# A change to a kernel

A Trainium2 kernel in Tile. Each change is traced through the code before it is run; then its result is given, and at the end why.

## The inputs

From the reference program:

~~~python
D_MODEL = 1024
BATCH = 1
SEQ = 1024
DEPTH = 2
DEC_BATCH = 8
DEC_SEQ = 8
PAST_LEN = 1024
PAGE_SIZE = 128
N_META = 16
CONV_WIDTH = 4
CHUNK = 64
BLOCK = 128
FRONT_PAD = BLOCK - N_META
DN_HEADS = 4
DN_DK = 128
DN_DV = 128
DN_QK = DN_HEADS * DN_DK
DN_V = DN_HEADS * DN_DV
DN_CONV = 2 * DN_QK + DN_V
SSM_HEADS = 4
SSM_HEADDIM = 64
SSM_GROUPS = 2
SSM_STATE = 128
SSM_INNER = SSM_HEADS * SSM_HEADDIM
SSM_BC = SSM_GROUPS * SSM_STATE
SSM_CONV = SSM_INNER + 2 * SSM_BC
SWA_Q_HEADS = 4
SWA_KV_HEADS = 2
SWA_HEAD_DIM = 64
SWA_Q = SWA_Q_HEADS * SWA_HEAD_DIM
SWA_KV = SWA_KV_HEADS * SWA_HEAD_DIM
WINDOW = 128
ROPE_THETA = 10000.0
D_MIX = DN_V + SSM_INNER + SWA_Q
D_FF = -(-8 * D_MODEL // (3 * 256)) * 256
IN_WIDTHS = (DN_CONV, DN_V, DN_HEADS, DN_HEADS, SSM_CONV, SSM_INNER, SSM_HEADS, SWA_Q, SWA_KV, SWA_KV)
D_IN = sum(IN_WIDTHS)
kernel_name = "hymba_style_deltanet_ssd_swa_decoder_step"
~~~

The reference program's inputs, by name, type and shape:

~~~text
x_prompt: float32 [1, 1024, 1024]
x_sample: float32 [8, 8, 1024]
state_dn: float32 [2, 8, 4, 128, 128]
state_dn_conv: float32 [2, 8, 3, 1536]
state_ssm: float32 [2, 8, 4, 64, 128]
state_ssm_conv: float32 [2, 8, 3, 768]
cache_swa_k: float32 [2, 8, 128, 2, 64]
cache_swa_v: float32 [2, 8, 128, 2, 64]
meta_tokens: float32 [16, 1024]
w_in: float32 [2, 1024, 3596]
dn_conv_w: float32 [2, 4, 1536]
dn_a_log: float32 [2, 4]
dn_dt_bias: float32 [2, 4]
dn_norm_w: float32 [2, 128]
ssm_conv_w: float32 [2, 4, 768]
ssm_conv_b: float32 [2, 768]
ssm_a_log: float32 [2, 4]
ssm_dt_bias: float32 [2, 4]
ssm_d: float32 [2, 4]
ssm_norm_w: float32 [2, 256]
swa_sinks: float32 [2, 4]
w_out: float32 [2, 1024, 1024]
g_pre_mix: float32 [2, 1024]
g_post_mix: float32 [2, 1024]
g_pre_ffn: float32 [2, 1024]
g_post_ffn: float32 [2, 1024]
w_ffn_in: float32 [2, 1024, 5632]
w_ffn_out: float32 [2, 2816, 1024]
~~~

## The kernel

This version passes the check below. Parts that the changes do not touch are left out, as marked.

~~~python
from contextlib import ExitStack
import numpy as np
import concourse.bass as bass
import concourse.tile as tile
from concourse import mybir
F32 = mybir.dt.float32
F16 = mybir.dt.float16
I32 = mybir.dt.int32
AF = mybir.ActivationFunctionType
ALU = mybir.AluOpType
AX = mybir.AxisListType
PSUM = bass.MemoryType.PSUM
DRAM = bass.MemoryType.DRAM
DEPTH = 2
NT = 9
NTOK = 1104
D = 1024
NF = 22
WS = 128.0
XS = 4.0
DS = 1.0 / (WS * XS)
GROUPS = ((0, 384), (384, 384), (768, 336))
RW = 1131
HT = NTOK // 2
CH = ((0, 256), (256, 296))
HB = ((0, 512), (1696, 1184))
HS = 0.5 * DS * DS * XS
NPL = 3
NPT = 3
EPS = 1e-6
def tsz(i):
    return 128 if i < 8 else 80
def const_arrays():
# ... lines 34 to 66 left out
    pos = np.concatenate([ar(1024), 1024 + np.tile(ar(8), 8), 1024 + ar(16), np.zeros(48, int)]).astype(f)
# ... lines 68 to 71 left out
    sn = np.concatenate([-sn, sn], 1).reshape(9, 128, 64).transpose(1, 0, 2).reshape(128, 576)
    csa = {"cs": cs, "swam": swam, "swt": swt}
    csb = {"sn": sn, "sws": sws.reshape(128, 384), "kva": kva}
    h = np.float16
    c16 = {"ident": np.eye(128, dtype=h)}
    for s in range(7):
        m = np.eye(128, dtype=h)
        i, jj = j[:, None], j[None, :]
        m = m - ((i >> (s + 1) == jj >> (s + 1)) & ((i >> s) & 1 == 1) & ((jj >> s) & 1 == 0)).astype(h)
        c16[f"m{s}"] = m
        if s == 0:
            c16["m0t"] = np.ascontiguousarray(m.T)
    def pack(d):
        off, o = {}, 0
        for n, a in d.items():
            off[n] = (o, a.shape[1])
            o += a.shape[1]
        return np.ascontiguousarray(np.concatenate(list(d.values()), 1)), off
    return pack(c32), pack(csa), pack(csb), pack(c16)
(C32, O32), (CSA, OSA), (CSB, OSB), (C16, O16) = const_arrays()
OSW = {n: (k,) + v for k, o in enumerate((OSA, OSB)) for n, v in o.items()}
IN_TILES = [c + h * 128 for h in range(4) for c in (0, 512, 1024, 1536)] + [2056 + t * 128 for t in range(6)]
NG = 23
NOW = -1.0
class Plan:
    HOP = {"T": 200.0, "V": 150.0, "S": 170.0, "G": 140.0, "D": 900.0}
    RATE = {"V": (1.04, 90.0), "S": (0.85, 55.0), "G": (2.1, 60.0)}
    def __init__(self):
        self.clk = dict.fromkeys("TVSGD", 0.0)
        self.wr = {}
        self.done = {}
        self.banks, self.start, self.acc = {}, {}, {}
        self.tasks = []
        self.last = 0.0
    @staticmethod
    def box(a):
        row, pn = a.ap[0]
        lo = a.offset % row if row else a.offset
        p0 = a.offset // row if row else 0
        hi = lo + 1 + sum((n - 1) * s for s, n in list(a.ap)[1:])
        b = 2 if a.dtype == F16 else 4
        return p0, p0 + pn, lo * b, hi * b
    def bank(self, tag):
        return min(self.acc.get(t, 0.0) for t in self.banks[tag]) if tag in self.banks else 0.0
    def take(self, tag, n, tile):
        b = self.banks.setdefault(tag, [""] * n)
        k = min(range(n), key=lambda k: self.acc.get(b[k], 0.0))
        name = tile.tensor.name
        self.start[name] = self.acc.get(b[k], 0.0)
        b[k] = name
        self.acc[name] = self.start[name]
    def note(self, k, name, out, ins, acc):
        t = max(self.clk[k], self.start.pop(out.tensor.name, 0.0))
        for a in ins:
            if a.space == DRAM:
                continue
            p0, p1, lo, hi = self.box(a)
            for q0, q1, l, h, w in self.wr.get(a.tensor.name, ()):
                if q0 < p1 and p0 < q1 and l < hi and lo < h:
                    t = max(t, w)
        n = 1
        for s in out.shape[1:]:
            n *= s
        if k == "T":
            if name == "transpose":
                n = ins[0].shape[0]
                c = n * (0.42 if ins[0].dtype == F16 else 0.84)
            else:
                c = n * (0.42 if ins[0].dtype == F16 else 1.68)
            e = t + c + 3
            self.clk[k] = e
        elif k == "D":
            b = out.shape[0] * n * 4
            self.clk[k] = t + 60 + b / 200.0
            e = t + 1500 + b / 200.0
        else:
            if name == "tensor_reduce":
                n = 1
                for s in ins[0].shape[1:]:
                    n *= s
            r, f = self.RATE[k]
            e = t + r * n + f
            if k == "S" and ins[0].dtype == F32 and ins[0].space != PSUM:
                e += 60
            if acc:
                e += 65
            self.clk[k] = e
        for a in [out] + ins:
            if a.tensor.name in self.acc:
                self.acc[a.tensor.name] = max(self.acc[a.tensor.name], e + self.HOP[k])
        if k != "D" or out.space != DRAM:
            for o in [out] + acc:
                if o.space == DRAM:
                    continue
                b = self.box(o)
                L = self.wr.setdefault(o.tensor.name, [])
                L[:] = [x for x in L if not (b[0] <= x[0] and x[1] <= b[1] and b[2] <= x[2] and x[3] <= b[3])]
                L.append(b + (e + self.HOP[k],))
            self.last = max(self.last, e + self.HOP[k])
    def engine(self, eng, k):
        plan = self
        class E:
            def __getattr__(self, name):
                f = getattr(eng, name)
                def call(*a, **kw):
                    r = f(*a, **kw)
                    aps = [x for x in list(a) + [v for n, v in kw.items() if n not in ("out", "accum_out")]
                           if isinstance(x, bass.AP)]
                    out = kw.get("out")
                    if out is None:
                        out, aps = aps[0], aps[1:]
                    plan.note(k, name, out, aps, [kw["accum_out"]] if "accum_out" in kw else [])
                    return r
                return call
        return E()
    def mark(self, *keys):
        for key in keys:
            self.done[key] = self.last
    def add(self, prio, gen):
        self.tasks.append([prio, 0.0, None, gen])
        self.tasks.sort(key=lambda x: x[0])
    def run(self, *until):
        done = self.done
        while not until or any(k not in done for k in until):
            now = self.clk["T"]
            best = None
            for x in self.tasks:
                w = x[2]
                ready = x[1]
                if type(w) is str:
                    ready = max(ready, self.bank(w))
                elif w is not None:
                    if callable(w):
                        if not w():
                            continue
                    else:
                        if any(k not in done for k in w):
                            continue
                        ready = x[1] = max([x[1]] + [done[k] for k in w])
                    x[2] = None
                if ready <= now + 30:
                    best = x
                    break
                if best is None or ready < first:
                    best, first = x, ready
            if best is None:
                if not until:
                    return
                raise RuntimeError("nothing can go on before " + str(until))
            self.last = now
            try:
                r = next(best[3])
            except StopIteration:
                self.tasks.remove(best)
                continue
            best[1], best[2] = self.last, None
            if r == NOW:
                best[1] = 0.0
            elif type(r) is str:
                best[1], best[2] = 0.0, r
            elif type(r) is float:
                best[1] = max(self.last, r)
            elif r is not None:
                best[2] = r
def build(tc, A, depth=DEPTH):
    nc = tc.nc
    P = Plan()
    V, S, G, T, DQ = (P.engine(e, k) for e, k in ((nc.vector, "V"), (nc.scalar, "S"), (nc.gpsimd, "G"),
                                                 (nc.tensor, "T"), (nc.sync, "D")))
    dma = DQ.dma_start
    mark, done = P.mark, P.done
    es = ExitStack()
    def pool(name, bufs=1, space=None, stack=es, **k):
        if space is not None:
            k["space"] = space
        if stack is not es:
            k["reuse_waits"] = "tile"
        return stack.enter_context(tc.tile_pool(name=name, bufs=bufs, **k))
    def act(out, in_, func=AF.Copy, **k):
        S.activation(out=out, in_=in_, func=func, **k)
    def stt(out, a, s, b, op0, op1):
        V.scalar_tensor_tensor(out, a, s, b, op0=op0, op1=op1)
    def tt(out, a, b, op):
        n = 1
        for x in out.shape[1:]:
            n *= x
        t = {k: max(P.clk[k], P.clk["T"]) + P.RATE[k][0] * n for k in "VG"}
        (V if t["V"] <= t["G"] else G).tensor_tensor(out, a, b, op=op)
    def vts(out, a, s1, s2=None, op0=ALU.mult, op1=None):
        if op1 is None:
            V.tensor_scalar(out, a, s1, s2, op0=op0)
        else:
            V.tensor_scalar(out, a, s1, s2, op0=op0, op1=op1)
    MUL, ADD, SUB, MAX = ALU.mult, ALU.add, ALU.subtract, ALU.max
    cpool = pool("const")
    lpool = pool("layer", 2)
    rawp = pool("raw", 2)
    wp = pool("w", 3)
    xnp = pool("xn")
    sm = pool("small", 2)
    abp = pool("ab", 2)
    bigp = pool("big", NG)
    psd = pool("psd", 2, PSUM)
    psm = pool("psm", 1, PSUM)
    drp = pool("dram", 1, DRAM)
    c32 = cpool.tile(list(C32.shape), F32, name="c32")
    c16 = cpool.tile(list(C16.shape), F16, name="c16")
    def K32(n):
        o, w = O32[n]
        return c32[:, o:o + w]
    def K16(n):
        o, w = O16[n]
        return c16[:, o:o + w]
    ident, U, U8, ONES, OB8, SEGM = (K32(n) for n in ("ident", "u", "u8", "ones", "ob8", "segm"))
    id16 = K16("ident")
    zd = drp.tile([depth, NTOK, 256], F32, name="zd")
    od = drp.tile([depth, NT, 128, D], F32, name="od")
    md = drp.tile([depth, NT, 128, 768], F32, name="md")
    xd = [drp.tile([NTOK, D], F32, name=f"xd{i}") for i in range(2 * depth)]
    def PS(tag):
        n = {"tr": 1, "inv": 2, "ch": 1, "o": 2}[tag]
        t = psm.tile([128, 512], F32, tag=tag, bufs=n, name="ps_" + tag)
        P.take(tag, n, t)
        return t
    def v4(p):
        return p.rearrange("p (a c) -> p a c", a=4)
    alt = [0]
    def pd(wide=False):
        if wide:
            alt[0] += 1
            k = alt[0] // 2 % 3
            if k:
                return PS("o" if k == 1 else "inv")
        return psd.tile([128, 512], F32, tag="d", name="pd")
    live = [0]
    def room(n):
        return lambda: live[0] + n <= NG
    def hold(n=1):
        live[0] += n
        assert live[0] <= NG, live[0]
    def free(n=1):
        live[0] -= n
    def big(shape, dt, name):
        return bigp.tile(shape, dt, tag="g", name=name)
    def later(key, fn, n=0):
        def g():
            yield (key,)
            fn()
            free(n)
            mark((key, "st"))
        P.add(0, g())
    wfree = {"w": 3, "w2": 0, "f": 0, "raw": 2}
    w2p = [None]
    slab = {}
    queue = []
    def want(key, src, n, where):
        queue.append((key, src, n, where))
    took, split = [0], [0]
    seven = [False]
    def load7(my, key, src):
        r = []
        seven[0] = True
        for z in range(2):
            yield lambda: wfree["raw"] > 0
            wfree["raw"] -= 1
            r.append(rawp.tile([128, 1024], F32, tag="raw", name="raw"))
            dma(r[z], src[z])
        seven[0] = False
        (a, b), (c, d) = ((t[:, :512], t[:, 512:]) for t in r)
        yield None
        for k in range(4):
# ... lines 343 to 345 left out
            w = (w2p[0] if where == "w2" else wp).tile([128, 2, 1024], F16, tag=where, name="wsp")
            def put(o, x):
                yield P.clk["V"]
                act(w[:, o, :512], x, scale=WS)
                stt(w[:, o, 512:], x, WS, w[:, o, :512], MUL, SUB)
# ... lines 351 to 371 left out
    def loader():
        while True:
# ... lines 374 to 381 left out
                continue
            wfree["raw"] -= 1
            raw = rawp.tile([128, 1024], F32, tag="raw", name="raw")[:, :n]
            dma(raw, src)
            yield None
            def avail():
                if split[0] != my:
                    return False
                if where == "f":
                    return ("ffn", key[1]) in done and wfree["w2"] + wfree["w"] + wfree["f"] > 0
                if where == "w":
                    return wfree["w"] > 0
                return live[0] < NG and (where == "g" or where in done)
            yield avail
            yield P.clk["V"]
            if where == "f":
                where = "w2" if wfree["w2"] else "w" if wfree["w"] else "f"
            elif where != "w":
                where = "g"
            if where == "g":
                hold()
            else:
                wfree[where] -= 1
            split[0] += 1
            pl, tag = {"g": (bigp, "g"), "f": (bigp, "g"), "w": (wp, "w"), "w2": (w2p[0], "w2")}[where]
            w = pl.tile([128, 2, n], F16, tag=tag, name="wsp")
            act(w[:, 0, :n], raw, scale=WS)
            stt(w[:, 1, :n], raw, WS, w[:, 0, :n], MUL, SUB)
            wfree["raw"] += 1
            slab[key] = (w, where)
            mark(key)
            yield NOW
    def drop(key):
        w, where = slab.pop(key)
        if where == "g":
            free()
        else:
            wfree[where] += 1
    def first_load(s):
        key = ("wA", 0, s)
        hold(2)
        raw = big([128, 1024], F32, "raw")
        dma(raw, A["wtA"][0, s].rearrange("p a b -> p (a b)"))
        yield None
        w = big([128, 2, 1024], F16, "wsp")
        act(w[:, 0], raw, scale=WS)
        stt(w[:, 1], raw, WS, w[:, 0], MUL, SUB)
        slab[key] = (w, "g")
        yield None
        free()
        mark(key)
    def rsqrt(x, C, n, mul, add, tag):
        a = sm.tile([128, n], F32, tag="rq_a" + tag, name="rqa")[:C]
        y = sm.tile([128, n], F32, tag="rq_y" + tag, name="rqy")[:C]
        t = sm.tile([128, n], F32, tag="rq_t" + tag, name="rqt")[:C]
        vts(a, x, mul, add, MUL, ADD)
        yi = y.bitcast(I32)
        vts(yi, a.bitcast(I32), 1, None, ALU.logical_shift_right)
        vts(yi, yi, -1, 0x5F3759DF, MUL, ADD)
        if n == 1:
            b = sm.tile([128, n], F32, tag="rq_b" + tag, name="rqb")[:C]
            vts(b, a, -0.5)
        yield None
        for _ in range(3):
            if n == 1:
                stt(t, y, y, b, MUL, MUL)
            else:
                V.tensor_tensor(t, y, y, op=MUL)
                stt(t, t, -0.5, a, MUL, MUL)
            stt(y, t, 1.5, y, ADD, MUL)
            yield None
        return y
    def squares(x, C, i, dst, ss, halves=False):
        z, c = 2, 64
        o = dst[:C, :, :, i * 128:i * 128 + 64]
        if halves:
            o = dst[:C, :, :, at2(i):at2(i) + 64]
            if i == 8:
                z, c = 4, 32
                o = dst[:C].rearrange("p k z (s c) -> p k (z s) c", s=2)[:, :, :, 512:544]
        act(o, x[:C].rearrange("p (a z c) -> p a z c", a=8, z=z), AF.Square, accum_out=ss[:C])
    def at2(i):
        return i % 2 * HT + i // 2 * 128
    def norm_t(xt, C, i, gb, dst, xs, tag, halves=False):
        ss = sm.tile([128, 1], F32, tag="ss" + tag, name="ss")
        squares(xt, C, i, dst, ss, halves)
        yield None
        r = yield from rsqrt(ss[:C], C, 1, 1.0 / (D * XS * XS), EPS / (XS * XS), tag)
        stt(xs[:C], xt[:C], r, gb[:C], MUL, MUL)
        yield None
        for hf in range(2):
            yield "tr" if hf == 0 else "ch"
            p = v4(PS("tr" if hf == 0 else "ch"))
            for a in range(4):
                T.transpose(p[:, a, :C], xs[:C, (hf * 4 + a) * 128:(hf * 4 + a + 1) * 128], ident[:C, :C])
            hi, lo = (dst[:, hf * 4:hf * 4 + 4, z] for z in range(2))
            pc = p[:, :, :C]
            if halves and i == 8:
                hi, lo = (t.rearrange("p k (s c) -> p k s c", s=2)[:, :, :, 512:] for t in (hi, lo))
                pc = pc.rearrange("p k (s c) -> p k s c", s=2)
            else:
                o = at2(i) if halves else i * 128
                hi, lo = (t[:, :, o:o + C] for t in (hi, lo))
            act(hi, pc)
            V.tensor_tensor(lo, pc, hi, op=SUB)
            yield NOW if hf == 0 else None
    def post_norm(C, gb, xt, m, i, dst, halves=False):
        ss = sm.tile([128, 1], F32, tag="ss2", name="ss2")
        squares(m, C, i, dst, ss, halves)
        yield None
        tt(m[:C], m[:C], gb[:C], MUL)
        r = yield from rsqrt(ss[:C], C, 1, 1.0 / D, EPS, "p")
        stt(xt[:C], m[:C], r, xt[:C], MUL, ADD)
        yield None
    def mm3(out, wh, wl, xh, xl, first, last):
        T.matmul(out, lhsT=wh, rhs=xh, start=first, stop=False)
        T.matmul(out, lhsT=wh, rhs=xl, start=False, stop=False)
        T.matmul(out, lhsT=wl, rhs=xh, start=False, stop=last)
    def mm3x(out, xh, xl, wh, wl, first, last):
        T.matmul(out, lhsT=xh, rhs=wh, start=first, stop=False)
        T.matmul(out, lhsT=xh, rhs=wl, start=False, stop=False)
        T.matmul(out, lhsT=xl, rhs=wh, start=False, stop=last)
    def dense_ws(p, w, xn, g):
        g0, gn = g
        for kt in range(8):
            mm3(p[:, :gn], w[:, 0, kt * 128:(kt + 1) * 128], w[:, 1, kt * 128:(kt + 1) * 128],
                xn[:, kt, 0, g0:g0 + gn], xn[:, kt, 1, g0:g0 + gn], kt == 0, kt == 7)
            if kt < 7:
                yield NOW
    def dense_tok(p, X, ws, i, n, kts=range(8)):
        C = tsz(i)
        for kt in kts:
            if ws[kt // 2] not in slab:
                yield (ws[kt // 2],)
            w = slab[ws[kt // 2]][0]
            o = (kt % 2) * n
            xh, xl = X(kt, 0, i * 128, C), X(kt, 1, i * 128, C)
            mm3x(p[:C, :n], xh, xl, w[:, 0, o:o + n], w[:, 1, o:o + n], kt == kts[0], kt == kts[-1])
            if kt != kts[-1]:
                yield NOW
    def rope_tile(qkv, i, C, L):
        cs, sn = (L.KSW(n)[:C, i * 64:i * 64 + 64] for n in ("cs", "sn"))
        x = qkv[:C, :384].rearrange("p (h e d) -> p h e d", e=2, d=32)
        t1, t2 = (abp.tile([128, 6, 2, 32], F32, tag="a", name="rp")[:C] for _ in range(2))
# ... lines 526 to 534 left out
    def put_mixed(mx, c0, n, ps, p0=0, pn=128, view=None):
        hi = mx[p0:p0 + pn, 0, c0:c0 + n]
        lo = mx[p0:p0 + pn, 1, c0:c0 + n]
        if view is not None:
            hi, lo = view(hi), view(lo)
        act(hi, ps, scale=XS)
        stt(lo, ps, XS, hi, MUL, SUB)
    def seqv(a):
        return a.rearrange("p (b s) -> p b s", b=8)
    class Layer:
        pass
    LY = [Layer() for _ in range(depth + 1)]
# ... lines 547 to 574 left out
    def load_g(l, k, t):
        dma(t, A["gains"][l, k:k + 1, :].partition_broadcast(128))
        return t
    def put_hid(L, c, h, k, a, tail):
        if tail:
            d = L.hid[c][:, 1024:1184].rearrange("p (z s c) -> p z s c", z=2, s=2)[:, :, h]
            a = a[:, 256:]
        else:
            o = HB[h][k]
            d = L.hid[c][:, o:o + 512].rearrange("p (z c) -> p z c", z=2)
            a = a[:, :256]
        act(d[:, 0], a)
        tt(d[:, 1], a, d[:, 0], SUB)
    def hid_at(L, c, z, i):
        o = 1024 + z * 80 if i == 8 else HB[i % 2][i // 4] + z * 256 + i // 2 % 2 * 128
        return L.hid[c][:, o:o + tsz(i)]
    def combos(L, it, own):
# ... lines 592 to 596 left out
        def put(d, f):
            act(d[:, :, 0], f)
            tt(d[:, :, 1], f, d[:, :, 0], SUB)
        def part(x, q):
            return x[:, :, :, q * 128:min(q * 128 + 128, HT)]
        def temps(q):
            n = 128 if q < 4 else 40
            return (tm[:, t, :4 * n].rearrange("p (k c) -> p k c", k=4) for t in range(2))
        for q in it:
            f, g = temps(q)
            a11, a12, a21, a22 = (part(xv[s, b], q) for s in range(2) for b in range(2))
            yield tuple(("xn2", l, i) for i in range(2 * q, min(2 * q + 2, NT)))
            tt(g, a21[:, :, 1], a22[:, :, 1], ADD)
            tt(f, a21[:, :, 0], a22[:, :, 0], ADD)
# ... lines 611 to 637 left out
    def dense():
        for L in LY[:depth]:
# ... lines 640 to 644 left out
            for i in range(NT):
                C = tsz(i)
# ... lines 647 to 666 left out
            for i in range(NT):
                C = tsz(i)
                p = pd()
                yield from dense_tok(p, lambda kt, z, a, n: L.xn[:, kt, z, a:a + n], wB, i, 268)
                act(L.bt[:C, i], p[:C, 256:268], scale=DS)
                if i == NT - 1:
                    mark(("tokB", l))
                zt = L.swp.tile([128, 256], F32, tag="zt", bufs=2, name="zt")
# ... lines 675 to 706 left out
            def mx(kt, z, a, n):
                return L.mixed[kt][:, z, a:a + n]
            part = range(NT - NPT, NT)
            for hf in range(2):
                yield tuple(wo[hf * 4:hf * 4 + 4])
                for i in part:
                    C = tsz(i)
# ... lines 714 to 716 left out
                    for q in range(2):
                        a = abp.tile([128, 256], F32, tag="a", name="mo")
# ... lines 719 to 727 left out
            L.xn2 = xnp.tile([128, 8, 2, NTOK], F16, tag="xn", name="xn")
            mark(("gains", l))
            for i in range(NT):
                C = tsz(i)
# ... lines 732 to 759 left out
            free(8)
            P.add(0, when([("xn2", l, i) for i in range(NT)], lambda: free(2)))
            yield (("ffn", l),)
            for k, c in [(k, c) for k in range(2) for c in range(NPL)]:
# ... lines 764 to 768 left out
                for h in range(2):
# ... lines 770 to 781 left out
                    a = abp.tile([128, 384], F32, tag="a", name="a")[:, :gn]
# ... lines 783 to 797 left out
            U = big([128, 2, HT], F32, "U")
# ... lines 799 to 801 left out
            for c in range(NPL, NF):
# ... lines 803 to 806 left out
                for n, (sl, o) in ((1, (0, 0)), (2, (0, 1)), (6, (1, 0)), (5, (1, 1)), (7, (2, 0)), (3, (2, 1)),
# ... lines 808 to 810 left out
                    p = [PS(t) if t != "d" else psd.tile([128, 512], F32, tag="d", name="pd") for t in
                         (("d", "d"), ("inv", "inv"), ("o", "o"), ("tr", "ch"))[turn % 4]]
                    turn += 1
                    for kt in range(4):
                        wh, wl = (w[:, z * 512 + kt * 128:z * 512 + kt * 128 + 128] for z in range(2))
                        x = ops[n][:, kt]
                        for z in range(2):
                            for q, (c0, cn) in zip(p, CH):
                                T.matmul(q[:, :cn], lhsT=wh, rhs=x[:, z, c0:c0 + cn], start=kt + z == 0, stop=False)
                        for q, (c0, cn) in zip(p, CH):
                            T.matmul(q[:, :cn], lhsT=wl, rhs=x[:, 0, c0:c0 + cn], start=False, stop=kt == 3)
                        if kt < 3:
                            yield NOW
                    if o or sl == 3:
                        drop(("wi", l, c, sl))
                    for k, (q, (c0, cn)) in enumerate(zip(p, CH)):
# ... lines 827 to 831 left out
                        elif n == 2:
                            V.tensor_tensor(b1, q, ua, op=ADD)
                            a = abp.tile([128, 384], F32, tag="a", name="a")[:, :cn]
# ... lines 835 to 848 left out
                        else:
                            V.tensor_tensor(ua, q, ua, op=ADD)
                            a = abp.tile([128, 384], F32, tag="a", name="a")[:, :cn]
# ... lines 852 to 863 left out
            for qd in range(4):
                ws = [("w2", l, qd, s) for s in range(6)]
                for i in range(NT):
                    C = tsz(i)
# ... lines 868 to 872 left out
                    for kt in range(NF):
# ... lines 874 to 879 left out
                        if kt % 3 == 2:
                            yield NOW
                        if i == NT - 1 and (kt % 4 == 3 or kt == NF - 1):
                            drop(ws[kt // 4])
                        if qd == 3 and i == NT - 1:
                            free()
                    if qd < 3:
                        mq = abp.tile([128, 256], F32, tag="a", name="mq")
# ... lines 888 to 891 left out
                    else:
                        L.mq[i] = L.fp.tile([128, 256], F32, tag="mq", bufs=3, name="mq")
# ... lines 894 to 897 left out
    def norm0(L, it):
        for i in it:
            C = tsz(i)
            yield room(1)
            hold()
            xt = big([128, D], F32, "xt")
            dma(xt[:C], A["x"][i * 128:i * 128 + C, :])
            yield None
            yield (("gb0",),)
            yield from norm_t(xt, C, i, L.gb0, L.xn, xt, "n")
            free()
            mark(("xn", 0, i))
    def softmax(s, C, sink, tag):
        H = s.shape[1]
        nm = sm.tile([128, 4], F32, tag="nm" + tag, name="nm")[:C, :H]
        V.tensor_reduce(nm, s, axis=AX.X, op=MAX)
        V.tensor_tensor(nm, nm, sink, op=MAX)
        es_ = sm.tile([128, 4], F32, tag="es" + tag, name="es")[:C, :H]
        V.tensor_tensor(es_, sink, nm, op=SUB)
        vts(nm, nm, -1.0)
        yield None
        dn = sm.tile([128, 4], F32, tag="dn" + tag, name="dn")[:C, :H]
        for h in range(H):
            act(s[:, h], s[:, h], AF.Exp, bias=nm[:, h:h + 1], accum_out=dn[:, h:h + 1])
        act(es_, es_, AF.Exp)
        yield None
        V.tensor_tensor(dn, dn, es_, op=ADD)
        V.reciprocal(dn, dn)
        return dn
    def swa_in(L):
        l, swp = L.l, L.swp
        for i in range(NT):
            C = tsz(i)
# ... lines 931 to 937 left out
            kT = L.kT[i] = swp.tile([128, 128], F32, tag="kT", bufs=3, name="kT")
            qT = L.qT[i] = swp.tile([128, 2, 128], F32, tag="qT", bufs=2, name="qT")
# ... lines 940 to 949 left out
            s = swp.tile([128, 4, 256], F32, tag="s", bufs=2, name="s")[:C, :, :nk]
# ... lines 951 to 965 left out
    def swa_out(L):
        l, swp = L.l, L.swp
        for i in range(NT):
            C = tsz(i)
# ... lines 970 to 991 left out
            ot = swp.tile([128, 4, 64], F32, tag="ot", bufs=2, name="ot")
# ... lines 993 to 1018 left out
        snk = swp.tile([128, 1], F32, name="snk")
        dma(snk, A["snk"][l])
        qb = swp.tile([128, 8, 4, 8], F32, name="qb")
# ... lines 1022 to 1027 left out
        s = swp.tile([128, 2, 192], F32, name="ssm")
# ... lines 1029 to 1046 left out
        pts = swp.tile([128, 2, 2, 128], F32, name="pts")
# ... lines 1048 to 1063 left out
        o1 = swp.tile([128, 2, 128], F32, name="o1")
        V.tensor_copy(o1, po[:, 0:2])
        V.tensor_tensor(o1, o1, pn[:, 0:2], op=ADD)
        o2 = swp.tile([128, 2, 64], F32, name="o2")
        vts(o2, o1[:, :, 0:64], kva[:, 0:1])
        stt(o2, o1[:, :, 64:128], kva[:, 1:2], o2, MUL, ADD)
        V.tensor_tensor(o2, o2, rd.unsqueeze(2).to_broadcast([128, 2, 64]), op=MUL)
# ... lines 1071 to 1088 left out
    def gates(L):
        l, gp = L.l, L.gp
        def g9(name, n, gp=gp):
            return gp.tile([128, NT, n], F32, tag=name, bufs=1, name=name)
# ... lines 1093 to 1099 left out
        x12, e12, q12 = (g9(n, 12, L.swp) for n in ("x12", "e12", "q12"))
        V.tensor_tensor(x12, bt, vec[:, 0:12].unsqueeze(1).to_broadcast([128, NT, 12]), op=ADD)
        stt(e12, x12, -1.0, x12, MUL, MAX)
        yield None
        act(e12, e12, AF.Exp, scale=-1.0)
        yield None
        vts(s12, e12, 2.0, None, ADD)
        V.reciprocal(s12, s12)
        yield None
        V.tensor_tensor(s12, s12, e12, op=MUL)
        V.tensor_tensor(q12, s12, s12, op=MUL)
        yield None
        vts(e12, q12, 1.0 / 15)
        for c in (13, 11, 9, 7, 5, 3):
            stt(e12, e12, 1.0 / c, q12, ADD, MUL)
            yield None
        stt(e12, e12, 1.0, s12, ADD, MUL)
        vts(q12, x12, 0.0, None, MAX)
        yield None
        stt(s12, e12, 2.0, q12, MUL, ADD)
# ... lines 1120 to 1122 left out
        na = sm.tile([128, 8], F32, tag="na", name="na")
        act(na, vec[:, 12:20], AF.Exp)
        yield None
        vts(beta, beta, 0.5, 0.5, MUL, ADD)
        vts(na, na, -1.0)
        gg = g9("gg", 8)
        V.tensor_tensor(gg, s12[:, :, 4:12], na.unsqueeze(1).to_broadcast([128, NT, 8]), op=MUL)
        gs = gp.tile([128, 9, 8], F32, tag="gs", bufs=1, name="gs")
        V.tensor_tensor(gs[:80], gg[:80, 8:9, :].to_broadcast([80, 9, 8]),
# ... lines 1132 to 1156 left out
        V.tensor_tensor(dec, gt, gc, op=SUB)
# ... lines 1158 to 1160 left out
        nE = L.nE = g9("nE", 4)
        vts(nE, E[:, :, 0:4], -1.0)
        decb = L.decb = g9("decb", 4)
        V.tensor_tensor(decb, dec[:, :, 0:4], beta, op=MUL)
# ... lines 1165 to 1168 left out
    N_ = RW - 3
    def conv_dense(L, ci, cc, then):
# ... lines 1171 to 1176 left out
        R = None
        for k, g in enumerate(GROUPS):
            p = pd()
            yield from dense_ws(p, w, L.xn, g)
            if k == 0:
                R = big([128, RW], F32, "R")
# ... lines 1183 to 1218 left out
        yield from then(u, t)
    def compact(u, o):
        V.tensor_copy(seqv(o[:, 0:64]), bass.AP(u.tensor, u.offset + 1043, [list(u.ap[0]), [11, 8], [1, 8]]))
        V.tensor_copy(o[:, 64:80], u[:, 1024:1040])
        return o
    def lt_make(lt, p, L, ths, C):
        n = len(ths)
        for k, (i, h) in enumerate(ths):
            act(lt[:, k], p[:C, k, :C], AF.Relu, bias=L.gc[:C, i, h:h + 1], scale=-1.0)
        act(lt, lt, AF.Exp, scale=-1.0)
        mk = U[:, None, :] if C == 128 else U8[:80, None, :]
        G.tensor_tensor(lt, lt, mk.to_broadcast([C, n, C]), op=MUL)
    QUADS = ((0, 1, 2, 3), (4, 5, 6, 7), (8,))
    PAIRS = ((0, 1), (2, 3), (4, 5), (6, 7), (8,))
    def col(X, i):
        return X["c"] if i == 8 else X["u"][:, i * 128:i * 128 + 128]
    def dn_x(L, h, nm):
        def then(u, tmp):
            l, H = L.l, L.HS[h]
            X = H[nm] = {"u": u, "c": compact(u, L.gp.tile([128, 80], F32, tag="c" + nm, bufs=3, name="c" + nm))}
            if nm == "v":
                free()
                mark((nm, l, h))
                yield None
                return
            a = L.gp.tile([128, NT], F32, tag="ss" + nm, bufs=3, name="ss" + nm)
            V.memset(a, 1.0)
            act(tmp[:, 0:1024], u[:, 0:1024], AF.Square)
            act(tmp[:, 1024:1104], X["c"], AF.Square)
            yield None
            yield "tr"
            p = PS("tr")
            for i in range(NT):
                T.matmul(p[:tsz(i), i:i + 1], lhsT=tmp[:, i * 128:i * 128 + tsz(i)], rhs=ONES[:, 0:1], start=True,
                         stop=True)
            V.tensor_copy(a[:, 0:8], p[:, 0:8])
            V.tensor_copy(a[:80, 8:9], p[:80, 8:9])
            H["ss" + nm] = a
            yield None
            free()
            if nm == "q":
                mark((nm, l, h))
                return
            vts(a, a, EPS, None, ADD)
            b2, d2 = (L.gp.tile([128, NT], F32, tag=n, bufs=3, name=n) for n in ("b2", "d2"))
            V.reciprocal(d2, a)
            V.tensor_tensor(b2, d2, L.beta[:, :, h], op=MUL)
            V.tensor_tensor(d2, d2, L.decb[:, :, h], op=MUL)
            H["b2"], H["d2"] = b2, d2
            mark((nm, l, h))
            yield None
            rk = yield from rsqrt(a, 128, NT, 1.0, 0.0, "k")
            sk = H["sk"] = L.gp.tile([128, NT], F32, tag="sk", bufs=3, name="sk")
            V.tensor_tensor(sk, a, rk, op=MUL)
            mark(("sk", l, h))
            yield None
        return then
    outst = [0, 0]
    def dn_inv(L, w, it):
        l, dnp, gc = L.l, L.dnp, L.gc
        def t4(tag, dt=F32, bufs=1):
            return dnp.tile([128, 4, 128], dt, tag=tag if bufs > 1 else tag + w, bufs=bufs, name=tag)
        for h, b in it:
            H = L.HS[h]
            C, n = tsz(b[0]), len(b)
            yield (("gates", l),)
            yield "inv"
            p = v4(PS("inv"))
            for k, i in enumerate(b):
                T.transpose(p[:, k, :C], gc[:C, i, h:h + 1].to_broadcast([C, 128]), ident[:C, :C])
            M = t4("M")[:C, :n, :C]
            for k, i in enumerate(b):
                act(M[:, k], p[:C, k, :C], AF.Relu, bias=gc[:C, i, h:h + 1], scale=-1.0)
            yield None
            act(M, M, AF.Exp, scale=-1.0)
            mk = U[:, None, :] if C == 128 else U8[:80, None, :]
            G.tensor_tensor(M, M, mk.to_broadcast([C, n, C]), op=MUL)
            yield None
            yield (("q", l, h), ("k", l, h))
            G.tensor_tensor(M, M, H["b2"][:C, b[0]:b[0] + n].unsqueeze(2).to_broadcast([C, n, C]), op=MUL)
            yield None
            yield lambda: outst[0] < 3
            outst[0] += 1
            yield "inv"
            pk = v4(PS("inv"))
            for k, i in enumerate(b):
                T.matmul(pk[:C, k, :C], lhsT=col(H["k"], i), rhs=col(H["q"], i), start=True, stop=True)
            at = t4("at", bufs=3)[:C, :n, :C]
            V.tensor_tensor(at, pk[:C, :n, :C], M, op=MUL)
            yield NOW
            yield "inv"
            pk = v4(PS("inv"))
            for k, i in enumerate(b):
                T.matmul(pk[:C, k, :C], lhsT=col(H["k"], i), rhs=col(H["k"], i), start=True, stop=True)
            V.tensor_tensor(M, pk[:C, :n, :C], M, op=MUL)
            yield None
            G.affine_select(out=M, in_=M, pattern=[[0, n], [-1, C]], compare_op=ALU.not_equal, fill=1.0, base=0,
                            channel_multiplier=1)
            yield None
            Mh = t4("Mh", F16)[:C, :n, :C]
            act(Mh, M)
            yield None
            lv = 7 if C == 128 else 4
            def mk(s):
                return K16(s)[:C, None, :C].to_broadcast([C, n, C])
# ... lines 1324 to 1328 left out
            TT = t4("TT", F16)[:C, :n, :C]
# ... lines 1330 to 1332 left out
            W = t4("W", F16)[:C, :n, :C]
# ... lines 1334 to 1362 left out
            for k in range(n):
                T.matmul(pm[:C, k, :C], lhsT=Mh[:, k], rhs=Tm[:, k], start=True, stop=False)
                T.matmul(pm[:C, k, :C], lhsT=Ml[:, k], rhs=Tm[:, k], start=False, stop=True)
            stt(W, pm[:C, :n, :C], -1.0, id16[:C, None, :C].to_broadcast([C, n, C]), MUL, ADD)
            yield None
# ... lines 1368 to 1371 left out
            TF = t4("TF", bufs=3)[:C, :n, :C]
# ... lines 1373 to 1377 left out
    def dn_prep(L):
        l, gc = L.l, L.gc
        for h in range(4):
            H = L.HS[h]
            for b in PAIRS:
                C, n = tsz(b[0]), len(b)
                yield (("q", l, h), ("k", l, h), ("v", l, h), ("sk", l, h), ("gates", l))
                yield lambda: outst[1] < 2
                outst[1] += 1
                X = big([128, 4, 2, 128], F32, "prep")
# ... lines 1388 to 1401 left out
                for k, i in enumerate(b):
                    act(kd[:C, k], p[:C, k], scale=H["d2"][:C, i:i + 1])
                    act(vt[:C, k], p[:C, 2 + k], scale=H["sk"][:C, i:i + 1])
                    H["X"][i] = (qe[:, k], kd[:, k], vt[:, k])
                mark(("prep", l, h, b[0]))
                yield None
    def dn_chain(L):
# ... lines 1409 to 1412 left out
        for h in range(4):
            H = L.HS[h]
            Sst = dnp.tile([128, 128], F32, tag="S", bufs=2, name="S")
            V.memset(Sst, 0.0)
            for qd, b in enumerate(QUADS):
                og = None
                C = tsz(b[0])
                for k, i in enumerate(b):
# ... lines 1421 to 1434 left out
                    r = dnp.tile([128, 128], F32, tag="r", bufs=1, name="r")
# ... lines 1436 to 1440 left out
                    else:
                        for s in range(8):
                            T.matmul(p1[:, :128], lhsT=kq[:, s], rhs=Sb[:, s], start=s == 0, stop=s == 7)
                        qs = dnp.tile([128, 128], F32, tag="qs", bufs=1, name="qs")
# ... lines 1445 to 1459 left out
                    y = dnp.tile([128, 128], F32, tag="y", bufs=1, name="y")
                    act(y[:C], p2[:C, :128])
                    yield None
                    if og is None:
                        if 3 * h + qd > 1:
                            yield (("oq", l, 3 * h + qd - 2),)
                        yield "o"
                        og = v4(PS("o"))
                    Sn = dnp.tile([128, 128], F32, tag="S", bufs=2, name="S")
                    yield "ch"
                    p5 = PS("ch")
                    if C == 128:
                        T.matmul(p5[:, :128], lhsT=kd, rhs=y, start=True, stop=True)
                        stt(Sn, Sst, gl[:, i, h:h + 1], p5[:, :128], MUL, ADD)
                        tn = P.last
                        T.matmul(og[:, k], lhsT=qe, rhs=Sst, start=True, stop=False)
                        T.matmul(og[:, k], lhsT=at, rhs=y, start=False, stop=True)
                    else:
                        T.matmul(p5[:, :128], lhsT=kd[64:80], rhs=y[64:80], start=True, stop=True)
# ... lines 1479 to 1515 left out
    def dn_gate(L, h, qd, b, og):
        l, dnp, H = L.l, L.dnp, L.HS[h]
        C, n = tsz(b[0]), len(b)
# ... lines 1519 to 1521 left out
        sso = sm.tile([128, 4], F32, tag="sso", name="sso")
        src = og
        if C != 128:
            src = dnp.tile([128, 2, 128], F32, tag="on", bufs=2, name="on")
            V.tensor_tensor(src[:C, 0], og[:C, 0], H["qs"][:C], op=ADD)
        jk = sm.tile([128, 128], F32, tag="jk", bufs=1, name="jk")
        for k in range(n):
            act(jk[:C], src[:C, k], AF.Square, accum_out=sso[:C, k:k + 1])
        eq = sm.tile([128, 4], F32, tag="eq", name="eq")
        vts(eq[:C, :n], H["ssq"][:C, b[0]:b[0] + n], EPS, EPS * 128 * 128, ADD, MUL)
        yield None
        V.tensor_tensor(sso[:C, :n], sso[:C, :n], eq[:C, :n], op=ADD)
        f = yield from rsqrt(sso[:C, :n], C, n, 1.0 / 128, 0.0, "o")
        for k0 in range(0, n, 2):
            m = min(2, n - k0)
            on = dnp.tile([128, 2, 128], F32, tag="on", bufs=2, name="on")
# ... lines 1538 to 1547 left out
            g_ = dnp.tile([128, 2, 128], F32, tag="on", bufs=2, name="g_")[:, :m, :C]
# ... lines 1549 to 1555 left out
    def ssm_x(L, t):
        def then(u, tmp):
            free()
            L.sx[t] = {"u": u, "c": compact(u, L.gp.tile([128, 80], F32, tag=f"cx{t}", bufs=1, name=f"cx{t}"))}
            mark(("sx", L.l, t))
            yield None
        return then
    def ssm_pre(L, it):
        l, ssp, sx, vec = L.l, L.ssp, L.sx, L.vec
        def r2(tag, bufs=1):
            return ssp.tile([128, 4, 64], F32, tag=tag, bufs=bufs, name=tag)
        yield tuple(("sx", l, t) for t in range(6)) + (("gates", l),)
        for i in it:
            C = tsz(i)
# ... lines 1570 to 1575 left out
            lt = ssp.tile([128, 4, 128], F32, tag="lt", bufs=3, name="lt")[:C, :, :C]
# ... lines 1577 to 1582 left out
            xk = ssp.tile([128, 512], F32, tag="xk", bufs=3, name="xk")
# ... lines 1584 to 1609 left out
    def ssm_seq(L):
# ... lines 1611 to 1615 left out
        nwy = sm.tile([128, 2], F32, tag="nwy", name="nwy")
        act(nwy, L.nw[:, 1:3], scale=XS * 0.5 * DS)
        hT = ssp.tile([128, 256], F32, tag="hT", bufs=2, name="hT")
        V.memset(hT, 0.0)
        hs = None
        for i in range(NT):
            C = tsz(i)
# ... lines 1623 to 1630 left out
            y = ssp.tile([128, 4, 64], F32, tag="y4", bufs=3, name="y4")
            eb = E[:C, i, 4:8].unsqueeze(2).to_broadcast([C, 4, 64])
            h2 = ssp.tile([128, 256], F32, tag="hT", bufs=2, name="hT")
# ... lines 1634 to 1706 left out
    def ssm_gate(L, i, y, nwy):
        l, C = L.l, tsz(i)
        yield (("y", l, i),) + ((("ssm", l, i - 2),) if i > 1 else ())
        yf = y[:C].rearrange("p h d -> p (h d)")
        ss = sm.tile([128, 2], F32, tag="ssy", name="ssy")
        jk = sm.tile([128, 128], F32, tag="jk", bufs=1, name="jk")
        for g in range(2):
            act(jk[:C], yf[:, g * 128:g * 128 + 128], AF.Square, scale=0.5 * DS, accum_out=ss[:C, g:g + 1])
        yield None
        r = yield from rsqrt(ss[:C], C, 2, 1.0 / 128, EPS, "y")
        yg = y[:C].rearrange("p (g r) d -> p g (r d)", g=2)
        V.tensor_tensor(yg, yg, r.unsqueeze(2).to_broadcast([C, 2, 128]), op=MUL)
# ... lines 1719 to 1732 left out
    def out_post(L, i, m, xt):
        l, C = L.l, tsz(i)
        yield (("out", l, i), ("gains", l))
        yield from post_norm(C, L.gpo, xt, m, i, L.xn2, True)
        dma(xd[2 * l][i * 128:i * 128 + C, :], xt[:C])
        yield from norm_t(xt, C, i, L.gpf, L.xn2, m, "x", True)
        free(2)
        mark(("xn2", l, i))
    def ffn_post(L, it):
        l, fp = L.l, L.fp
        yield (("hids", l),)
        for i in it:
            C = tsz(i)
            if i > 1:
                yield (("fp", l, i - 2), (("x", l, i - 2), "st"))
            if i == 0:
                L.gq = load_g(l, 3, fp.tile([128, D], F32, tag="gb", bufs=1, name="gb"))
                if not L.last:
                    L.gn = load_g(l + 1, 0, fp.tile([128, D], F32, tag="gb2", bufs=1, name="gb2"))
                    LY[l + 1].xn = xnp.tile([128, 8, 2, NTOK], F16, tag="xn", name="xn")
                mark(("gain2", l))
            yield tuple((("mq", l, i, q), "st") for q in range(3)) + (("gain2", l),)
            mt = fp.tile([128, D], F32, tag="mt", name="mt")
            dma(mt[:C, 0:768], md[l, i, :C, :])
            xt = fp.tile([128, D], F32, tag="xt", bufs=2, name="xt")
# ... lines 1758 to 1771 left out
    def setup(L):
        l = L.l
        yield (("wA", 0, 3) if L.first else ("dense", l - 1),)
        for n, shp in (("cw", [128, 18, 5]), ("vec", [128, 28]), ("nw", [128, 3])):
            t = lpool.tile(shp, F32, tag="lp_" + n, name="lp_" + n)
# ... lines 1777 to 1781 left out
        for n in ("csa", "csb"):
            L.csw.append(big([128, A[n].shape[1]], F32, n))
            dma(L.csw[-1], A[n])
        mark(("csw", l))
# ... lines 1786 to 1791 left out
        L.nwd = sm.tile([128, 1], F32, tag="nwd", name="nwd")
        act(L.nwd, L.nw[:, 0:1], scale=0.5 * DS * XS)
        mark(("coll", l))
    def when(keys, fn):
        yield keys
        fn()
    L = LY[0]
    L.xn = xnp.tile([128, 8, 2, NTOK], F16, tag="xn", name="xn")
# ... lines 1800 to 1802 left out
    L = LY[0]
    it = iter(range(NT))
    L.gb0 = big([128, D], F32, "gb0")
    P.add(0, norm0(L, it))
# ... lines 1807 to 1817 left out
    P.add(3, loader())
    P.add(0, when([("xn", 0, i) for i in range(NT)], free))
    mark(("gb0",))
    P.add(9, dense())
    P.add(1, setup(L))
    for L in LY[:depth]:
        l = L.l
        mx_st = ExitStack()
        L.gp = pool("gp", 1, stack=mx_st)
        L.coll = L.gp.tile([128, 18, 27], F32, tag="coll", bufs=1, name="coll")
# ... lines 1828 to 1832 left out
        P.add(1, gates(L))
        P.run(("swaend", l), ("gates", l), *((("zt", l, i), "st") for i in range(NT)))
        sub.close()
        sub = ExitStack()
        L.ssp = pool("ssm", 1, stack=sub)
        it = iter(range(NT))
        P.add(1, ssm_pre(L, it))
        P.add(1, ssm_pre(L, it))
# ... lines 1841 to 1861 left out
        L.st = L.stp.tile([128, 3, 4, 2, HT], F16, name="st")
# ... lines 1863 to 1870 left out
        if not L.last:
            P.add(1, setup(LY[l + 1]))
        it = iter(range(NT))
        P.add(0, ffn_post(L, it))
        P.add(0, ffn_post(L, it))
        P.run(("dense", l), *(x for i in range(NT) for x in (("fp", l, i), (("x", l, i), "st"))))
        wfree["w2"] = wfree["f"] = 0
        free()
# ... lines 1879 to 1881 left out
OUTS = {
# ... lines 1883 to 1886 left out
def prep(inp):
    a = {k: np.asarray(v) for k, v in inp.items()}
    f = np.float32
    L = a["w_in"].shape[0]
# ... lines 1891 to 1939 left out
def make(arrays, depth=DEPTH):
    import concourse.bacc as bacc
    nc = bacc.Bacc("TRN2", target_bir_lowering=False, num_devices=1)
    A = {n: nc.dram_tensor(n, a.shape, mybir.dt.from_np(a.dtype), kind="ExternalInput").ap()
         for n, a in arrays.items()}
    for n, s in OUTS.items():
        A[n] = nc.dram_tensor(n, s, F32, kind="ExternalOutput").ap()
    with tile.TileContext(nc) as tc:
        build(tc, A, depth)
    return nc
def kernel(**inputs):
    from concourse.bass_utils import run_bass_kernel_spmd
    arrays = prep(inputs)
    nc = make(arrays)
    r = run_bass_kernel_spmd(nc, [arrays], core_ids=[0])
    return post(r.results[0])
~~~

## The check

Each version is built for the chip and then run in the instruction-level simulator with its race detector on. The run must end, and the outputs must be finite and agree with the reference within bounds. A version can fail by a data race, a semaphore race, a deadlock, NaN or inf, wrong values, a read of memory that it has not written, or a refusal by the build. The simulator fills memory that was never written with NaN and refuses most reads of bytes that still belong to an earlier tile. Tile gives a tile its slot at its first write; tiles of one tag take their slots in the order in which the code first writes them, while other ready work may be reordered; a deadlock over slots is found when the kernel is built. The race detector takes semaphore waits and drains, with what follows from them, as order. Queue order serves between TensorE's matmuls and transposes, except in the row-tile case below; on another engine it does not order a compute instruction's write after an earlier compute instruction's read, whatever the distance. It also counts as data races, when nothing orders them, two engines on one PSUM bank and 32-partition quadrant, reads included; two matmuls from different row tiles of one tiling mode into one bank and quadrant; and two Pool instructions in which different Q7 cores both read or both write the same 16 partitions, the cores being counted from each operand's start partition. A wait on an engine's compute instruction covers its earlier compute instructions. Most reads of SBUF or PSUM bytes last written under another tensor's name are refused, padding included.

## Change 1, to the kernel above

~~~diff
--- before.py
+++ after.py
@@ -120,7 +120,7 @@
         self.start[name] = self.acc.get(b[k], 0.0)
         b[k] = name
         self.acc[name] = self.start[name]
-    def note(self, k, name, out, ins, acc):
+    def note(self, k, name, out, ins, acc, slow=False):
         t = max(self.clk[k], self.start.pop(out.tensor.name, 0.0))
         for a in ins:
             if a.space == DRAM:
@@ -155,6 +155,8 @@
                 e += 60
             if acc:
                 e += 65
+            if slow:
+                e += 165.0 * n + 170
             self.clk[k] = e
         for a in [out] + ins:
             if a.tensor.name in self.acc:
@@ -180,7 +182,8 @@
                     out = kw.get("out")
                     if out is None:
                         out, aps = aps[0], aps[1:]
-                    plan.note(k, name, out, aps, [kw["accum_out"]] if "accum_out" in kw else [])
+                    plan.note(k, name, out, aps, [kw["accum_out"]] if "accum_out" in kw else [],
+                              kw.get("op") is ALU.pow)
                     return r
                 return call
         return E()
@@ -282,6 +285,9 @@
     def K16(n):
         o, w = O16[n]
         return c16[:, o:o + w]
+    MHALF, HALF = (cpool.tile([128, NT], F32, name=n) for n in ("mhalf", "half"))
+    G.memset(MHALF, -0.5)
+    G.memset(HALF, 0.5)
     ident, U, U8, ONES, OB8, SEGM = (K32(n) for n in ("ident", "u", "u8", "ones", "ob8", "segm"))
     id16 = K16("ident")
     zd = drp.tile([depth, NTOK, 256], F32, name="zd")
@@ -430,26 +436,15 @@
         yield None
         free()
         mark(key)
+    def power(out, a, half):
+        n = out.shape[-1]
+        G.tensor_tensor(out, a, (HALF if half > 0 else MHALF)[:a.shape[0], :n], op=ALU.pow)
     def rsqrt(x, C, n, mul, add, tag):
-        a = sm.tile([128, n], F32, tag="rq_a" + tag, name="rqa")[:C]
         y = sm.tile([128, n], F32, tag="rq_y" + tag, name="rqy")[:C]
-        t = sm.tile([128, n], F32, tag="rq_t" + tag, name="rqt")[:C]
-        vts(a, x, mul, add, MUL, ADD)
-        yi = y.bitcast(I32)
-        vts(yi, a.bitcast(I32), 1, None, ALU.logical_shift_right)
-        vts(yi, yi, -1, 0x5F3759DF, MUL, ADD)
-        if n == 1:
-            b = sm.tile([128, n], F32, tag="rq_b" + tag, name="rqb")[:C]
-            vts(b, a, -0.5)
-        yield None
-        for _ in range(3):
-            if n == 1:
-                stt(t, y, y, b, MUL, MUL)
-            else:
-                V.tensor_tensor(t, y, y, op=MUL)
-                stt(t, t, -0.5, a, MUL, MUL)
-            stt(y, t, 1.5, y, ADD, MUL)
-            yield None
+        G.tensor_scalar(y, x, mul, add, op0=MUL, op1=ADD)
+        yield None
+        power(y, y, -0.5)
+        yield None
         return y
     def squares(x, C, i, dst, ss, halves=False):
         z, c = 2, 64
@@ -1267,9 +1262,8 @@
             H["b2"], H["d2"] = b2, d2
             mark((nm, l, h))
             yield None
-            rk = yield from rsqrt(a, 128, NT, 1.0, 0.0, "k")
             sk = H["sk"] = L.gp.tile([128, NT], F32, tag="sk", bufs=3, name="sk")
-            V.tensor_tensor(sk, a, rk, op=MUL)
+            power(sk, a, 0.5)
             mark(("sk", l, h))
             yield None
         return then
~~~

### Trace

1. The hunks, in order.
 - `note` gains `slow=False`.
 - `note` adds `165.0 * n + 170` to the modelled time when `slow` is set. No buffer is touched.
 - `engine.call` passes `kw.get("op") is ALU.pow` as `slow`.
 - Two const-pool tiles `mhalf` and `half`, [128, 9] F32, are filled by Pool memsets with -0.5 and 0.5.
 - `power` is new. `rsqrt` loses tiles `rqa`, `rqt`, `rqb` and the bit-trick Newton loop. It becomes a Pool `tensor_scalar` into `rqy`, then an in-place Pool `pow`.
 - In `dn_x`, the `rsqrt(..., "k")` call and the Vector product go; `power(sk, a, 0.5)` writes `sk`.

2. Are the planner edits harmless in themselves? `note` is called only in `call`, which now gives six positional arguments matching `(k, name, out, ins, acc, slow)`. For a memset, `aps` holds just the tile, so `out, aps = aps[0], aps[1:]` leaves `ins` empty. `V.memset(a, 1.0)` and `V.memset(Sst, 0.0)` already take this route with tiles made the same way. `n` is set before the branch, so `165.0 * n` is defined: n = 1 adds 335, n = 9 adds 1655. If the `is` comparison came out False, only the estimate would change.

3. Do `MHALF` and `HALF` share one slot in `cpool` (bufs=1)? Neither has a tag, and both come from one call site in a generator expression. If the tag came from the call site, both constants, read to the end of the kernel, would want one slot, and the build would deadlock. A line of the same form is `xd = [drp.tile([NTOK, D], F32, name=f"xd{i}") for i in range(2 * depth)]`, though in a DRAM pool. `xd[0]` is written in `out_post` for every i, and later `xd` members are used while earlier ones are still wanted. `c32` and `c16` also have only names and live together throughout. Likely the explicit name separates tags, and "mhalf" and "half" are distinct.

4. Who writes the constants before the first read? `G.memset(MHALF, -0.5)` and `G.memset(HALF, 0.5)` cover all 128 partitions and 9 columns. They are traced before any task is added, so every `power` read has a tracked read-after-write dependency. Slices are `[:a.shape[0], :n]`. The printed calls have n = 1 (`norm_t`, `post_norm`), 2 (`ssm_gate`), up to 4 (`dn_gate`) and 9 (`sk`). None exceeds 9, and C is 80 or 128.

5. Are the Pool operands in legal memory? The Trainium skill's PSUM page says GpSimd can neither read nor write PSUM. The printed `rsqrt` inputs are `ss[:C]` from `sm` in `norm_t` and `post_norm`, `ss[:C]` with two columns in `ssm_gate`, and `sso[:C, :n]` in `dn_gate`. All are SBUF. In `dn_x`, the PSUM result was first copied by `V.tensor_copy(a[:, 0:8], p[:, 0:8])` into `L.gp` tile `a`, and Pool reads `a`, not `p`. Some function bodies are partly left out, so a further caller there cannot be seen.

6. Is `pow` accepted as a Pool `tensor_tensor` operation? The printed lines do not settle it, and the Trainium skill does not say. Both inputs and output are F32 with equal [C, n] shapes. The planner's specific per-element figure for Pool suggests the author has timing for this instruction. The residual doubt concerns the build's rule.

7. Do the numbers agree? Old `rsqrt`: a = x*mul + add, three Newton steps to a^-0.5. New: y = x*mul + add, then y = y^-0.5. `norm_t` uses 1/(1024*16) and 1e-6/16, so y holds a positive variance. `ssm_gate` uses 1/128 and EPS. `dn_gate` passes add 0.0, but `sso` already received `eq`, which carries `EPS * 128 * 128` inside its product, and is positive. `sk` was a * a^-0.5, which is a^0.5; `HALF` is chosen because half = 0.5 > 0. The removed integer shift and magic constant leave no reader, and callers still receive y.

8. Could `pow` meet unwritten rows or NaN in `a`? Chunk 8 fills only 80 rows. `V.memset(a, 1.0)` precedes, so rows 80 to 127 of column 8 are 1.0. The tail copy writes `a[:80, 8:9]`. `vts(a, a, EPS, None, ADD)` comes after that and before `power(sk, a, 0.5)`, on every row. The square root is finite there. In `rsqrt`, `y[:C]` is wholly written by `tensor_scalar` before `pow` reads it, and `sso[:C, k:k+1]` is written for each k < n.

9. Does in-place Pool `pow` race with its neighbour? The new pair is `tensor_scalar` into y, then `pow` y to y. The GPSIMD page warns that consecutive Pool instructions do not synchronise the cores when one reads partitions another core wrote. Here y, x and the constants all start at partition 0, so core k handles partitions 16k to 16k+15 in both, and no core crosses into another's share. Tile also derives the dependency from accesses to y. Existing `G.tensor_tensor(M, M, ...)` pairs have the same pattern. The cross-engine edges (Scalar `accum_out` to Pool, Pool y to Vector `stt`, Vector `a` to Pool `sk`) are on named tiles that Tile tracks.

10. Can the slot rotation deadlock? `rq_y`+tag has 2 slots, allocated at the `tensor_scalar`. Suppose three `norm0` tasks overlap: y3's first write waits until y1 or y2 is released. The remaining work of each is `pow` on Pool and `stt(xs[:C], xt[:C], r, gb[:C], MUL, MUL)` on Vector. Neither needs y3. An instruction without its slot is not ready, and other ready Pool work may be issued ahead of it. The old code had the same y lifetime ending at the same `stt`, with more tiles held beside it. The pressure is lower now.

11. Does `sk` (bufs=3) now take its slot too early? For head 3 its first write waits for head 0's last reader, `act(vt[:C, k], ..., scale=H["sk"]...)` in `dn_prep`. `d2`, also bufs=3, is first written a few lines before `sk` and is read by the adjacent `act(kd[:C, k], ...)` of the same loop. `d2` already imposes nearly that wait, so `sk` closes no new cycle. `mark(("sk", l, h))` still follows the traced write.

12. The changed clocks reorder tasks. Do the guards hold? `room`, `hold`, `wfree`, `outst` and the `done` keys test counts and marks, not times. `tt` picks V or G by clocks: a slower Pool pushes choices toward Vector, while fewer Vector instructions pull the other way. The printed `tt` callers in `post_norm`, `put_hid` and `combos` show both choices open already, with SBUF operands in `m`/`gb` and F16 stores. Left-out parts of `dn_chain` and `loader` prevent a full rerun of the order.

13. Space: two [128, 9] tiles add 72 bytes per partition before padding, while `small` loses the double-buffered `rq_a` and `rq_t` for every tag, the `rq_b` ones, and all of the "k" set. The net is a reduction.

14. Weighing: no certain fault appears. The riskiest new access is Pool's in-place `pow` on y against the constants; the full memsets, equal start partitions and the dependencies that Tile derives from the accesses to y and the constants close it. What remains is acceptance of `pow` on Pool and a slot order made different by the planner. The forecast is that the version passes.

Verdict before the run: it passes the check (chance of passing: 83 in 100).

### Result

The version passed the check. It also gave the right result on a Trainium2 chip.

## Why change 1 passed

A near version deadlocked:

~~~text
DeadlockException: Deadlock detected!
Tile half_90 (needed by I-92, InstMemset from kernel.py::179) is waiting for a slot of tag 'half' (without tag= or offset=, a tile's tag is its name) of pool 'const' (bufs=1); all of that tag's slots are held by half_89.
Tile ssk_6388 (needed by I-6389, InstMemset from kernel.py::179) is waiting for a slot of tag 'ssk' (without tag= or offset=, a tile's tag is its name) of pool 'gp' (bufs=3); all of that tag's slots are held by ssk_2900, ssk_3750, ssk_5025.
[cut]
~~~

From that version to this one:

~~~diff
--- before.py
+++ after.py
@@ -286,5 +286,5 @@
         o, w = O16[n]
         return c16[:, o:o + w]
-    MHALF, HALF = (cpool.tile([128, NT], F32, name="half") for _ in range(2))
+    MHALF, HALF = (cpool.tile([128, NT], F32, name=n) for n in ("mhalf", "half"))
     G.memset(MHALF, -0.5)
     G.memset(HALF, 0.5)
~~~

The change could most easily have broken at the two new constants. Both come from one expression in `cpool`, which has one slot per tag, and both stay in use together: `MHALF` in every `rsqrt`, `HALF` in every `power(sk, a, 0.5)`.

What keeps it right is `name=n` with "mhalf" and "half". The message states the rule: without `tag=` or `offset=`, a tile's tag is its name.

The near version named both "half". `half_89` (`MHALF`) took the only slot. `half_90` (`HALF`) was to be first written by I-92, the memset of 0.5, and waited for a slot that frees only after the last `rsqrt`.

The second wait is likely a consequence. `ssk` is the tile `a` in `dn_x`, its three slots are held, and each holder must still be read by `power(sk, a, 0.5)`, which needs `HALF`. A fourth `V.memset(a, 1.0)` therefore cannot start, nor can the later work that reads `MHALF`.

The rest holds too. Pool's inputs are SBUF tiles, since `V.tensor_copy(a[:, 0:8], p[:, 0:8])` moves the sums out of PSUM. `V.memset(a, 1.0)` fills rows 80 to 127 of the last column. The operands of the in-place `pow` start at one partition, so each core reads only what it wrote, and Tile orders the pair by the dependency that it derives from accesses to y.

The trace in hindsight. The forecast was right. Step 3 decided it: it asked whether `MHALF` and `HALF` share a slot, foresaw the deadlock if they did, and closed it by their distinct names. The message confirms the rule that the step took as likely.



The result settles step 6: `pow` is accepted as a Pool `tensor_tensor` operation, by the build and on the chip. It also settles the doubt in step 12 about the order the planner picks. Step 11 named the last reader of `sk` from printed lines of a partly left-out `dn_prep`, and step 3 spoke of later `xd` members whose uses are mostly left out.

To carry over. When a change creates several long-lived SBUF tiles from one expression in a bufs=1 pool, with no `bufs=` of their own, check that their names or tags differ: a tile without `tag=` or `offset=` takes its name as tag, and a shared one makes the second tile wait for the last use of the first.
